# A change to a kernel

A Trainium2 kernel in raw Bass. Each change is traced through the code before it is run; then its result is given, and at the end why.

## The inputs

From the reference program:

~~~python
D_MODEL = 1024
BATCH = 1
SEQ = 512
DEPTH = 2
CHUNK = 64
N_MIXERS = 2
N_A_LAYERS = (DEPTH + 1) // 2
N_B_LAYERS = DEPTH // 2
SGU_CHUNK = 2 * CHUNK
SGU_HALF = D_MODEL
SGU_GROUPS = 16
SGU_GROUP_DIM = SGU_HALF // SGU_GROUPS
RWKV_HEAD_DIM = 64
RWKV_HEADS = D_MODEL // RWKV_HEAD_DIM
DECAY_LORA = 64
AAA_LORA = 64
GATE_LORA = 160
GN_EPS = 64e-5
N_SHIFT_MIX = 6
FFN_DIM = 2816
CONV_WIDTH = 3
RMS_EPS = 1e-6
DEPTH_2 = 1
GRID_W = 64
WIN_H_MAX = 8
WIN_W = 16
ATTN_HEADS = 8
ATTN_HEAD_DIM = 64
ATTN_WIDTH = ATTN_HEADS * ATTN_HEAD_DIM
DN_HEADS = 4
DN_HEAD_DIM = 128
DN_WIDTH = DN_HEADS * DN_HEAD_DIM
DN_CONV = 5
DN_CHUNK = 64
D_MIX = ATTN_WIDTH + DN_WIDTH
IN_COLS = 3 * ATTN_WIDTH + 4 * DN_WIDTH + 4 * DN_HEADS
N_GROUPS = 8
EXPERTS_PER_GROUP = 8
N_EXPERTS = N_GROUPS * EXPERTS_PER_GROUP
TOP_K_IN_GROUP = 2
D_EXPERT = D_MODEL // 4
MOE_BLOCK = 256
EPS = 1e-6
_drawn_inputs = setup_inputs
def setup_inputs(seed=0):
    out = dict(first_inputs(seed))
    for name, value in second_inputs(seed + 1).items():
        if name != "x":
            out[name + "_2"] = value
    return out
def setup_inputs(seed=0):
    import zlib
    import numpy as np
    out = dict(_drawn_inputs(seed))
    spreads = {}
    factors = {'sgu_g_v': 3.198,
     'rwkv_w1': 8.0,
     'rwkv_w2': 8.0,
     'rwkv_a1': 8.0,
     'rwkv_a2': 8.0,
     'rwkv_ln_b': 2.775,
     'ln1_g_2': 3.812,
     'attn_q_norm_g_2': 7.062,
     'attn_k_norm_g_2': 7.128,
     'attn_out_norm_g_2': 15.359,
     'dn_out_norm_g_2': 7.665,
     'ln2_g_2': 4.716,
     'router_group_b_2': 22.301,
     'router_expert_b_2': 16.935}
    for name, (base, spread) in spreads.items():
        noise = np.random.default_rng([zlib.crc32(name.encode()), seed]).standard_normal(out[name].shape)
        drawn = base * np.exp(spread * noise) if base else spread * noise
        out[name] = __import__('jax').numpy.asarray(drawn.astype(out[name].dtype))
    for name, factor in factors.items():
        out[name] = (out[name] * factor).astype(out[name].dtype)
    return out
~~~

## The kernel

This version passes the check below. Parts that the changes do not touch are left out, as marked.

~~~python
from contextlib import ExitStack
import numpy as np
import concourse.bass as bass
from concourse import mybir
F32 = mybir.dt.float32
F32R = mybir.dt.float32r
I32 = mybir.dt.int32
BF16 = mybir.dt.bfloat16
ALU = mybir.AluOpType
ACT = mybir.ActivationFunctionType
AX = mybir.AxisListType
MUL, ADD, SUB, MAX, MIN = ALU.mult, ALU.add, ALU.subtract, ALU.max, ALU.min
S = 512
# ... lines 14 to 34 left out
def const_columns():
# ... lines 36 to 38 left out
    for name, n in (("ident", 128), ("ones", 128), ("blk", 128), ("i2", 64), ("up", 128), ("lo", 128), ("eye16", 256),
# ... lines 40 to 45 left out
def constants():
# ... lines 47 to 54 left out
    put("ident", np.eye(128))
# ... lines 56 to 82 left out
        self.board, self.engine, self.sem = board, engine, sem
# ... lines 84 to 140 left out
    def wait_ge(self, sem, value):
        if self.real and self.met.get(sem.num, 0) < value:
            self.met[sem.num] = value
            self.real.wait_ge(sem, value)
# ... lines 145 to 197 left out
class Kit:
# ... lines 199 to 202 left out
        self.ps = ctx.enter_context(nc.psum_tensor("ps", [128, 8, 512], F32))
# ... lines 204 to 224 left out
    def cst(self, name, n, k=0):
        at = self.c[name] + k
        return self.CST[:, at:at + n]
# ... lines 228 to 230 left out
    def mask(self, name, n):
        return self.cst(name, 64).rearrange("p (a j) -> p a j", a=1).to_broadcast([128, n, 64])
    def memory(self):
        self.CST, self.PRM, at = self.lay(FIRST, ("cst", [128, self.c["n"]]), ("prm", [128, self.pc["n"]]))
# ... lines 235 to 370 left out
        self.before = {}
# ... lines 372 to 399 left out
    def signals(self):
# ... lines 401 to 428 left out
        (self.w_low, self.x_low, self.sumsq, self.normed, self.dve_out, self.conv, self.dve_mix, self.dve_scale, self.dve_solve,
         self.dve_diag, self.dve_recur, self.dve_group, self.dve_attn, self.dve_delta, self.dve_route, self.dve_expert) = (
            s(x, "DVE") for x in ("w_low", "x_low", "sumsq", "normed", "dve_out", "conv", "dve_mix", "dve_scale", "dve_solve",
                                  "dve_diag", "dve_recur", "dve_group", "dve_attn", "dve_delta", "dve_route", "dve_expert"))
# ... lines 433 to 459 left out
def gemm_pe(K, e, name, stage, nm, x_high, x_low, mt=2, at=0, ready=None, begin=0, between=None):
    use = K.u[stage if begin == 0 else f"{stage}{begin}"] - begin
# ... lines 462 to 485 left out
    for ch in chunks:
# ... lines 487 to 519 left out
def norm_pe(K, e, stage):
# ... lines 521 to 524 left out
    e.matmul(K.ps[:, u % 8], K.cst("ones", 128), K.T[0], start=True, stop=True).then_inc(*K.norm_sum.mark(stage))
# ... lines 526 to 533 left out
def x_high_act(K, e, stage, k, x, token, high, free=()):
# ... lines 535 to 566 left out
def norm_in_place_dve(K, e, stage, gain, gk, free=()):
# ... lines 568 to 625 left out
def last_norms_pe(K, e):
    for stage, room in (("n_ln1", K.T[0]), ("n_fin", K.T[4])):
# ... lines 628 to 631 left out
        e.matmul(K.ps[:, u % 8], K.cst("ones", 128), room, start=True, stop=True).then_inc(*K.norm_sum.mark(stage))
# ... lines 633 to 655 left out
def sgu_sp(K, e):
# ... lines 657 to 663 left out
    e.dma_start(K.CST[:, :], A["consts"]).then_inc(*K.const_in.landing("consts"))
# ... lines 665 to 687 left out
def first_norms_pe(K, e):
# ... lines 689 to 691 left out
    for n in range(4):
        last = e.matmul(K.ps[:, u % 8, n:n + 1], K.T[0][:, 128 * n:128 * n + 128], K.cst("ones", 1), start=True, stop=True)
    last.then_inc(*K.norm_sum.mark("n_col"))
    u = K.u["n_mix0"]
    e.matmul(K.ps[:, u % 8], K.cst("ones", 128), K.T[0], start=True, stop=True).then_inc(*K.norm_sum.mark("n_mix0"))
# ... lines 697 to 735 left out
    e.activation(K.T[5], rows, ACT.Ln, bias=K.prm("eps"), scale=1.0 / D).then_inc(*K.rstd.mark("n_mix0", "ln"))
# ... lines 737 to 739 left out
    e.activation(K.T[5], K.T[5], ACT.Exp, scale=-0.5).then_inc(*K.rstd.mark("n_mix0", "r"))
    for ch in range(4):
# ... lines 742 to 782 left out
    for ch in range(4):
# ... lines 784 to 837 left out
    gemm_pe(K, e, up, up, 2, K.XHA, K.XLA, ready=f"open{l}", between=lambda K, e: norm_pe(K, e, f"n_ffn{l}"))
# ... lines 839 to 981 left out
def project_pe(K, e):
# ... lines 983 to 987 left out
    for j in range(KT):
# ... lines 989 to 992 left out
        e.matmul(K.ps[:, u % 8], K.cst("blk", 128), K.AR[:, 0, j], start=True, stop=True).then_inc(*K.gemm_sum.mark("kk", j))
# ... lines 994 to 1006 left out
    for m in range(0, KT, 2):
        gemm_pe(K, e, "rwkv_v", "turn5", 2, *pair_of(K, 5), begin=m)
        for j in (m, m + 1):
# ... lines 1010 to 1013 left out
            e.matmul(K.ps[:, u % 8], K.cst("blk", 128), bonus_room(K, j), start=True, stop=True).then_inc(*K.scale_sum.mark(j))
# ... lines 1015 to 1177 left out
def values_pe(K, e):
    e.wait_ge(*K.act_out("turn5", KT - 1))
    for i in range(8):
# ... lines 1181 to 1183 left out
        for q in range(4):
            last = e.transpose(K.ps[:, i % 4, 128 * q:128 * q + 128], K.VF[:, 4 * half + q, 128 * n:128 * n + 128], K.cst("ident", 128))
# ... lines 1186 to 1237 left out
def diagonal_pool(K, e, name, T, TT, n0, free):
# ... lines 1239 to 1243 left out
    e.tensor_copy(X[:, 0].rearrange("p i j -> p (i j)"), K.cst("eye16", 256)).then_inc(*K.pool_solve.mark(name, "eye"))
# ... lines 1245 to 1267 left out
    e.tensor_copy(X[:, 1], X[:, 0].rearrange("p i j -> p j i")).then_inc(*K.dve_diag.mark(name, "both"))
# ... lines 1269 to 1307 left out
def solve_pool(K, e, q):
# ... lines 1309 to 1318 left out
    e.tensor_copy(X[:, 0].rearrange("p i j -> p (i j)"), K.cst("eye16", 256)).then_inc(*K.pool_solve.mark(name, "eye"))
# ... lines 1320 to 1327 left out
    for i in range(2):
        for l in (4, 5):
            M = K.T[2 * i + l - 4].rearrange("p (a j) -> p a j", j=64)
            e.tensor_tensor(M, MT[:, 8 * i:8 * i + 8], K.cst("up", 64, 64 * (l - 4)).rearrange("p (a j) -> p a j", a=1).to_broadcast(
                [128, 8, 64]), MUL).then_inc(*K.pool_solve.mark(q, "masked", i, l))
def front_pe(K, e, q):
# ... lines 1334 to 1354 left out
    for c in range(2):
        for jl in range(2):
            b = take()
            for n in range(4):
                f = 128 * n + 64 * c
                for left, p in ((K.KB, 64 * c), (K.B, 64 - 64 * c)):
                    last = e.matmul(K.ps[p:p + 64, b, 128 * n:128 * n + 128], left[:, 2 * q + jl, f:f + 64], K.cst("ident", 128),
# ... lines 1362 to 1379 left out
def front_act(K, e, q):
# ... lines 1381 to 1404 left out
    if q == 3:
        e.wait_ge(*K.dve_recur(0, "rh", 7))
# ... lines 1407 to 1441 left out
        e.tensor_tensor(pr, FB[:, i:i + 1, js].to_broadcast([128, n, n]), X[:, 0, js, js].rearrange("p j c -> p c j"), MUL).then_inc(
            *K.dve_diag.mark(name, n, "product"))
        e.wait_ge(*K.dve_diag(name, n, "product"))
        e.tensor_reduce(X[:, 0, i, js], pr, AX.X, ADD).then_inc(*K.dve_diag.mark(name, n, "sum"))
        if n % 2 == 0:
            yield
    e.wait_ge(*K.dve_diag(name, 15, "sum"))
    e.tensor_copy(X[:, 1], X[:, 0].rearrange("p i j -> p j i")).then_inc(*K.dve_diag.mark(name, "both"))
    yield from nothing(5)
def back_pe(K, e, q):
    TT = set_of(K, q)["TT"]
    v = 0
    def take():
        nonlocal v
        for t in solve_emptied(K, f"b{q}", v):
            e.wait_ge(*t)
        v += 1
        return solve_bank(f"b{q}", v - 1)
    e.wait_ge(*K.inv_in[f"rw{q}"](f"rw{q}", 7, 1))
    for l in (4, 5):
        for i in range(2):
            b = take()
            o = K.ps[:, b].rearrange("p (a j) -> p a j", j=64)
            M = K.T[2 * i + l - 4].rearrange("p (a j) -> p a j", j=64)
            e.wait_ge(*K.pool_solve(q, "masked", i, l))
            if l == 5:
                e.wait_ge(*K.dve_solve(q, 4, i, "TT"))
            for a in range(8):
                for h in (0, 64):
                    last = e.matmul(o[h:h + 64, a], M[h:h + 64, a], K.TN[h:h + 64, 8 * i + a], start=True, stop=True)
            last.then_inc(*K.solve_sum.mark(q, l, i, "Z"))
            yield
        for i in range(2):
            e.wait_ge(*K.act_solve(q, l, i, "Z"))
            for name, left, right in (("T", TT, K.ZZ), ("TT", K.ZZ, TT)):
                if l == 5 and name == "T":
                    continue
                b = take()
                o = K.ps[:, b].rearrange("p (a j) -> p a j", j=64)
                for a in range(8):
                    for h in (0, 64):
                        last = e.matmul(o[h:h + 64, a], left[h:h + 64, 8 * i + a], right[h:h + 64, 8 * i + a], start=True, stop=True)
                last.then_inc(*K.solve_sum.mark(q, l, i, name))
                yield
    yield from nothing(2)
def back_act(K, e, q):
    for l in (4, 5):
        for i in range(2):
            v = (0 if l == 4 else 6) + i
            e.wait_ge(*K.solve_sum(q, l, i, "Z"))
            e.activation(K.ZZ[:, 8 * i:8 * i + 8], K.ps[:, solve_bank(f"b{q}", v)].rearrange("p (a j) -> p a j", j=64), ACT.Copy).then_inc(
                *K.act_solve.mark(q, l, i, "Z"))
            K.board.empty(("solve", SOLVE_AT[f"b{q}"] + v), K.act_solve(q, l, i, "Z"))
            yield
        yield from nothing(4)
def back_dve(K, e, q):
    TT = set_of(K, q)["TT"]
    for l in (4, 5):
        yield from nothing(2)
        for i in range(2):
            names = ("T", "TT") if l == 4 else ("TT",)
            yield from nothing(len(names) - 1)
            for k, name in enumerate(names):
                v = 2 + 2 * i + k if l == 4 else 8 + i
                e.wait_ge(*K.solve_sum(q, l, i, names[-1]))
                X = (K.TN if name == "T" else TT)[:, 8 * i:8 * i + 8]
                if l == 5:
                    e.wait_ge(*K.dve_solve(q, 4, i, "TT"))
                e.tensor_tensor(X, K.ps[:, solve_bank(f"b{q}", v)].rearrange("p (a j) -> p a j", j=64), X, ADD).then_inc(
                    *K.dve_solve.mark(q, l, i, name))
                K.board.empty(("solve", SOLVE_AT[f"b{q}"] + v), K.dve_solve(q, l, i, name))
            yield
    yield from nothing(2)
def abreast(*stretches):
    left = list(stretches)
    while left:
        for g in list(left):
            try:
                next(g)
            except StopIteration:
# ... lines 1522 to 1527 stand in the diff
    for t in K.board.all_at("recur", q):
        e.wait_ge(*t)
    e.wait_ge(*K.dve_solve(q, 5, 1, "TT"))
    e.wait_ge(*K.act_solve(q, "akv", 1))
    for ch in range(8):
        n, c = ch // 2, ch % 2
        P_ = slice(64 - 64 * c, 128 - 64 * c)
        f = 64 * ch
        e.wait_ge(*(K.dve_recur(q, "st", ch - 1) if ch else K.dve_recur(q, "zero")))
        for par in range(2):
            r = slice(64 * par, 64 * par + 64)
            for jl in range(2):
                j = 2 * q + jl
# ... lines 1541 to 1546 stand in the diff
            for jl in range(2):
                hl = 2 * jl + par
# ... lines 1549 to 1554 stand in the diff
        if ch:
            e.wait_ge(*K.dve_recur(q, "y", ch - 1))
        for par in range(2):
            r = slice(64 * par, 64 * par + 64)
            for jl in range(2):
                e.matmul(K.ps[r, 3, 64 * jl:64 * jl + 64], turned_keys(K, q, c)[:, n, 128 * jl + 64 * par:128 * jl + 64 * par + 64],
                         K.VU[:, c, par, jl], start=True, stop=True)
        for par in range(2):
            r = slice(64 * par, 64 * par + 64)
            for jl in range(2):
# ... lines 1565 to 1570 stand in the diff
    def values(ch):
        p = slice(64 * (ch % 2), 64 * (ch % 2) + 64)
        if ch > 1:
            e.wait_ge(*K.recur_sum(q, ch - 2, "s"))
        elif q:
            e.wait_ge(*K.recur_sum(q - 1, 7, "s"))
        e.activation(K.VU[p, ch % 2], K.VT[p, ch // 2, 256 * q:256 * q + 256].rearrange("p (j a v) -> p a j v", j=2, a=2),
                     ACT.Copy).then_inc(*K.act_recur.mark(q, "v", ch))
    for t in K.board.all_at("recur", q):
        e.wait_ge(*t)
    values(0)
    for ch in range(8):
        c = ch % 2
        P_ = slice(64 - 64 * c, 128 - 64 * c)
        if ch < 7:
            values(ch + 1)
        yield
        e.wait_ge(*K.recur_sum(q, ch, "u"))
        e.activation(K.VU[P_, c], K.ps[P_, 2, 0:256].rearrange("p (a j v) -> p a j v", a=2, j=2), ACT.Copy).then_inc(
            *K.act_recur.mark(q, "u", ch))
        yield
        yield
def recur_dve(K, e, q):
    z = set_of(K, q)
    K.board.point("DVE", "recur", q)
    for t in K.board.all_at("recur", q):
        e.wait_ge(*t)
    e.memset(K.ST[:, :, :], 0.0).then_inc(*K.dve_recur.mark(q, "zero"))
    for ch in range(8):
        n, c = ch // 2, ch % 2
        P_ = slice(64 - 64 * c, 128 - 64 * c)
        e.wait_ge(*K.recur_sum(q, ch, "a"))
        e.tensor_tensor(K.RH[P_], K.ps[P_, 0:2, 0:128].rearrange("p a (j v) -> p a j v", j=2),
                        z["AKV"][P_, n].rearrange("p (a j v) -> p a j v", a=2, j=2), ADD).then_inc(*K.dve_recur.mark(q, "rh", ch))
        if ch:
            e.wait_ge(*K.dve_recur(q, "y", ch - 1))
        for par in range(2):
            e.tensor_copy(K.Y1[64 * par:64 * par + 64], K.ps[64 * par:64 * par + 64, par, 256:384].rearrange("p (j v) -> p j v", j=2)).then_inc(
                *K.dve_recur.mark(q, "y1", ch, par))
        yield
        yield
        e.wait_ge(*K.recur_sum(q, ch, "s"))
        e.tensor_tensor(K.ST[:, :, :], K.ST[:, :, :], K.ps[:, 3, 0:128].rearrange("p (j v) -> p j v", j=2), ADD).then_inc(
            *K.dve_recur.mark(q, "sum", ch))
        e.wait_ge(*K.dve_recur(q, "sum", ch))
        e.tensor_tensor(K.ST[:, :, :], K.ST[:, :, :], K.PC[:, 2 * q:2 * q + 2, ch:ch + 1].to_broadcast([128, 2, 64]), MUL).then_inc(
            *K.dve_recur.mark(q, "st", ch))
        e.tensor_tensor(K.AR[:, 1, 2 * q:2 * q + 2, 64 * ch:64 * ch + 64], K.ps[:, 3, 128:256].rearrange("p (j v) -> p j v", j=2),
                        K.Y1[:, :, :], ADD).then_inc(*K.dve_recur.mark(q, "y", ch))
        yield
def group_bank(K, js, i):
    if 6 in js:
        return (K.u["late_groups"] + i) % 8
    return 4 + (i + (6 if 3 in js else 0)) % 4
def group_room(K, js, i):
    return K.T[i + (3 if 3 in js else 0)]
def group_emptied(K, js, i):
    g = i + (6 if 3 in js else 0)
    if 6 in js:
        return []
    if g < 4:
        return K.board.emptied(("solve", SOLVE_AT["end"] - 4 + g))
    first, i = EARLY_GROUPS[(g - 4) // 6], (g - 4) % 6
    return [K.dve_group(first[i], "centred") if i < 3 else K.act_group(first[i - 3], "ln")]
def group_pe(K, e, js):
    w = len(js)
    K.board.point("PE", "group", js[0])
    for i, j in enumerate(js):
        for t in group_emptied(K, js, i):
            e.wait_ge(*t)
        e.wait_ge(*K.dve_recur(j // 2, "y", 7))
        e.matmul(K.ps[:, group_bank(K, js, i)], K.cst("blk", 128), K.AR[:, 1, j], start=True, stop=True).then_inc(*K.group_sum.mark(j, "mean"))
    yield
    yield
    for i, j in enumerate(js):
        for t in group_emptied(K, js, w + i):
            e.wait_ge(*t)
        e.wait_ge(*K.act_group(j, "square"))
        e.matmul(K.ps[:, group_bank(K, js, w + i)], K.cst("blk", 128), group_room(K, js, i), start=True, stop=True).then_inc(
            *K.group_sum.mark(j, "var"))
# ... lines 1651 to 1872 left out
def squares_pe(K, e, name, of):
    for m in range(8):
# ... lines 1875 to 1878 left out
        e.matmul(K.ps[:, u % 8], K.cst(of, 128), square_room(K, name, m), start=True, stop=True).then_inc(*K.norm_sum.mark(name, m))
def layer2_pe(K, e):
# ... lines 1881 to 1891 left out
    for n in range(4):
        last = e.transpose(K.ps[:, u % 8, 16 * n:16 * n + 16], ab_room(K)[:, 128 * n:128 * n + 128], K.cst("ident", 128)[0:16, 0:16])
# ... lines 1894 to 1903 left out
    e.matmul(K.ps[:, b, 0:16], K.cst("cumf", 128), GG[:, 0:16], start=True, stop=True)
    e.matmul(K.ps[:, b, 16:32], K.cst("cumb", 128), GG[:, 16:32], start=True, stop=True)
    e.matmul(K.ps[:, b, 32:64], K.cst("blk", 128), GG, start=True, stop=True)
    e.matmul(K.ps[:, b, 64:96], K.cst("half", 128), GG, start=True, stop=True)
    e.matmul(K.ps[:, b, 96:128], K.cst("half", 128, 128), GG, start=True, stop=True).then_inc(*K.delta_sum.mark("decay"))
# ... lines 1909 to 2107 left out
def inside_pe(K, e):
    for n in range(4):
        for d in range(2):
# ... lines 2111 to 2124 left out
            for h in range(4):
                last = e.matmul(K.ps[:, 4, 64 * h:64 * h + 64], K.GT[:, x % 2, h], K.cst("i2", 64), start=True, stop=True)
# ... lines 2127 to 2138 left out
def inside_dve(K, e):
    for n in range(4):
        o = K.ps[:, 5].rearrange("p (h a j) -> p h a j", h=4, a=2)
        for d in range(2):
# ... lines 2143 to 2149 left out
            e.tensor_tensor(K.GT[:, x % 2], K.cst("blk", 128).rearrange("p (a j) -> p a j", a=1).to_broadcast([128, 4, 128]),
# ... lines 2151 to 2177 left out
def attention_pe(K, e):
# ... lines 2179 to 2188 left out
    def turn(i):
# ... lines 2190 to 2192 left out
        for k in range(4):
            last = e.transpose(K.ps[:, 6, 128 * k:128 * k + 128], K.PM[i % 2][:, 128 * k:128 * k + 128], K.cst("ident", 128))
# ... lines 2195 to 2207 left out
    def rows(b):
# ... lines 2209 to 2211 left out
        for k in range(4):
            last = e.transpose(K.ps[:, 6, 128 * k:128 * k + 128], K.AO[:, 128 * k:128 * k + 128], K.cst("ident", 128))
# ... lines 2214 to 2327 left out
def delta_pe(K, e):
# ... lines 2329 to 2335 left out
    ident = K.cst("ident", 128)
    for n in range(4):
        b = take("dn_vk", 2 * n)
        for h in range(4):
            last = e.transpose(K.ps[:, b, 128 * h:128 * h + 128], K.DV[:, h, 128 * n:128 * n + 128], ident)
        last.then_inc(*K.delta_sum.mark("v", n))
        b = take("dn_vk", 2 * n + 1)
        for h in range(4):
            last = e.transpose(K.ps[:, b, 128 * h:128 * h + 128], K.KQ[:, 0, h, 128 * n:128 * n + 128], ident)
        last.then_inc(*K.delta_sum.mark("k", n))
    for d in range(2):
        for h in range(4):
            b = take("dn_q", 4 * d + h)
            for n in range(4):
                last = e.matmul(K.ps[:, b, 128 * n:128 * n + 128], K.sc["EG"][:, d, n, h:h + 1].to_broadcast([128, 128]), ident,
# ... lines 2351 to 2411 left out
        for d, (ch, n, hf, p) in enumerate(geo):
# ... lines 2413 to 2433 left out
        ch = s if d == 0 else 7 - s
# ... lines 2435 to 2470 left out
        for d, (ch, n, hf, p) in enumerate(chunks_of(s)):
# ... lines 2472 to 2519 left out
        for d, (ch, n, hf, p) in enumerate(geo):
# ... lines 2521 to 2526 left out
        for d, (ch, n, hf, p) in enumerate(geo):
# ... lines 2528 to 2537 left out
def delta_pool(K, e):
    for t in K.board.all_at("attended"):
        e.wait_ge(*t)
    for d in range(2):
        for l in (4, 5):
            for i in (2 * d, 2 * d + 1):
                e.tensor_tensor(masked_room(K, i, l), K.MM[:, 8 * i:8 * i + 8],
                                K.cst("up" if d else "lo", 64, 64 * (l - 4)).rearrange("p (a j) -> p a j", a=1).to_broadcast([128, 8, 64]),
# ... lines 2546 to 2560 left out
        for d, (ch, n, hf, p) in enumerate(chunks_of(s)):
# ... lines 2562 to 2571 left out
def out2_pe(K, e):
    for t in K.board.all_at("delta"):
        e.wait_ge(*t)
    for h in range(4):
        u = K.u["sq_oo"] + h
        e.wait_ge(*K.square("sq_oo", h))
        e.matmul(K.ps[:, u % 8], K.cst("ones", 128), K.T[h], start=True, stop=True).then_inc(*K.norm_sum.mark("sq_oo", h))
# ... lines 2579 to 2595 left out
        e.activation(K.T[h], K.T[h], ACT.Exp, scale=-0.5).then_inc(*K.rstd.mark("sq_oo", h, "r"))
# ... lines 2597 to 2623 left out
def along(K, name, n):
    return K.cst(name, n).rearrange("p (a j) -> p a j", a=1).to_broadcast([128, 4, n])
TOKS = [(n, half, x) for n in range(4) for half in range(2) for x in ("H", "XN")]
def route_pe(K, e):
# ... lines 2628 to 2637 left out
    for i, (n, half, x) in enumerate(TOKS):
# ... lines 2639 to 2641 left out
        for q in range(4):
            last = e.transpose(K.ps[:, u % 8, 128 * q:128 * q + 128], (K.H if x == "H" else K.XN)[:, 4 * half + q, 128 * n:128 * n + 128],
                               K.cst("ident", 128))
# ... lines 2645 to 2651 left out
    for n in range(4):
        for m in range(n):
            e.matmul(K.ps[:, b, 64 * n:64 * n + 64], K.cst("ones", 128), mm[:, m], start=m == 0, stop=False)
        e.matmul(K.ps[:, b, 64 * n:64 * n + 64], K.cst("tri", 128), mm[:, n], start=n == 0, stop=True)
    for m in range(4):
        last = e.matmul(K.ps[:, b, 256:320], K.cst("ones", 128), mm[:, m], start=m == 0, stop=m == 3)
# ... lines 2658 to 2685 left out
def route_dve(K, e):
# ... lines 2687 to 2743 left out
    e.tensor_tensor_scan(cum[:, :], K.cst("ones", 64), ob[:, :], 0.0, MUL, ADD).then_inc(*mark("cum"))
# ... lines 2745 to 2747 left out
    for s in range(2):
# ... lines 2749 to 2782 left out
        e.tensor_tensor(o[:, :, :], o[:, :, :], over(K.cst("pair", 4, 4 * s), 2 * NP), MUL).then_inc(*mark("slots", s))
# ... lines 2784 to 2798 left out
    e.tensor_tensor(ovf[:, :, :], cum[:, :].rearrange("p (a j) -> p a j", a=1).to_broadcast([128, NOV, 64]),
                    K.cst("iota16", NOV).rearrange("p (j a) -> p j a", a=1).to_broadcast([128, NOV, 64]), ALU.is_le).then_inc(*mark("over", 0))
# ... lines 2801 to 2825 left out
def load_gate_up(K, e, i, index=None):
# ... lines 2827 to 2836 left out
def load_down(K, e, i, index=None, counted=True):
# ... lines 2838 to 2867 left out
def turn_pe(K, e, q):
    v = K.XG[q % 3][:, :].rearrange("p (f k) -> p k f", k=KT)
    e.wait_ge(*gathered(K, q))
    for half in range(2):
# ... lines 2872 to 2875 left out
        for k in range(4):
            last = e.transpose(K.ps[:, 2 + half, 128 * k:128 * k + 128], v[:, 4 * half + k], K.cst("ident", 128))
# ... lines 2878 to 2917 left out
def turn_hidden_pe(K, e, q):
# ... lines 2919 to 2924 left out
    for j in range(2):
        last = e.transpose(K.ps[:, 2, 128 * j:128 * j + 128], v[:, j], K.cst("ident", 128))
# ... lines 2927 to 2961 left out
    before = {s: s.n for s in K.board.signals}
# ... lines 2963 to 2965 left out
def over_the_counts(K, e, engine, body, last=None):
# ... lines 2967 to 3002 left out
        K.regs[engine] = e.real.value_load(K.OVI[0:1, NOV:NOV + 1], min_val=0, max_val=NOV)
# ... lines 3004 to 3193 left out
        K = Kit(nc, ctx, A, out)
        K.skipped, K.regs, K.index = {}, {}, {}
# ... lines 3196 to 3327 left out
~~~

## The check

Each version is built for the chip and then run in the instruction-level simulator with its race detector on. The run must end, and the outputs must be finite and agree with the reference within bounds. A version can fail by a data race, a semaphore race, a deadlock, NaN or inf, wrong values, a read of memory that it has not written, or a refusal by the build. The simulator fills memory that was never written with NaN and refuses most reads of bytes that still belong to an earlier tile. The race detector takes semaphore waits and drains, with what follows from them, as order. Queue order serves between TensorE's matmuls and transposes, except in the row-tile case below; on another engine it does not order a compute instruction's write after an earlier compute instruction's read, whatever the distance. It also counts as data races, when nothing orders them, two engines on one PSUM bank and 32-partition quadrant, reads included; two matmuls from different row tiles of one tiling mode into one bank and quadrant; and two Pool instructions in which different Q7 cores both read or both write the same 16 partitions, the cores being counted from each operand's start partition. A wait on an engine's compute instruction covers its earlier compute instructions. Most reads of SBUF or PSUM bytes last written under another tensor's name are refused, padding included.

## Change 1, to the kernel above

~~~diff
--- before.py
+++ after.py
@@ -1522,6 +1522,8 @@
                 left.remove(g)
         if left:
             yield
+def between_pe(K, e, n):
+    e.matmul(K.ps[:, 3, 256:256 + n], K.cst("ident", 128), K.CST[:, 0:n], start=True, stop=True)
 def recur_pe(K, e, q):
     z = set_of(K, q)
     K.board.point("PE", "recur", q)
@@ -1541,6 +1543,7 @@
                 e.matmul(K.ps[P_, par, 64 * jl:64 * jl + 64], K.AR[r, 0, j, f:f + 64], K.ST[r, jl], start=True, stop=True)
                 last = e.matmul(K.ps[r, par, 256 + 64 * jl:256 + 64 * jl + 64], K.ST[r, jl], K.AR[r, 1, j, f:f + 64], start=True, stop=True)
         last.then_inc(*K.recur_sum.mark(q, ch, "a"))
+        between_pe(K, e, 128)
         yield
         e.wait_ge(*K.dve_recur(q, "rh", ch))
         for par in range(2):
@@ -1549,6 +1552,7 @@
                 last = e.matmul(K.ps[P_, 2, 128 * par + 64 * jl:128 * par + 64 * jl + 64], z["TT"][P_, 4 * hl + n], K.RH[P_, par, jl],
                                 start=True, stop=True)
         last.then_inc(*K.recur_sum.mark(q, ch, "u"))
+        between_pe(K, e, 128)
         yield
         e.wait_ge(*K.act_recur(q, "u", ch))
         e.wait_ge(*K.act_recur(q, "v", ch))
@@ -1565,6 +1569,7 @@
                 it = 4 * (2 * jl + par) + n
                 last = e.matmul(K.ps[r, 3, 128 + 64 * jl:192 + 64 * jl], K.VU[:, c, par, jl], z["RKB"][:, it, c], start=True, stop=True)
         last.then_inc(*K.recur_sum.mark(q, ch, "s"))
+        between_pe(K, e, 256)
         yield
 def recur_act(K, e, q):
     K.board.point("ACT", "recur", q)
~~~

### Trace

1. The diff, hunk by hunk.
- Hunk 1 adds `between_pe`: one matmul into `K.ps[:, 3, 256:256 + n]`, stationary `K.cst("ident", 128)`, moving `K.CST[:, 0:n]`, `start=True, stop=True`, with no wait and no increment.
- Hunk 2 calls it with n=128 after the mark `recur_sum(q, ch, "a")`: bank 3, columns 256:384, partitions 0 to 127.
- Hunk 3 calls it with n=128 after the mark `"u"`: the same region.
- Hunk 4 calls it with n=256 after the mark `"s"`: bank 3, columns 256:512, partitions 0 to 127.

2. Operands. The output ends at column 512, inside one bank of `[128, 8, 512]`. Both inputs are SBUF views of `K.CST`. The columns `ident` 128, `ones` 128 and `blk` 128 come first, so `CST[:, 0:256]` is in bounds. The DMA `e.dma_start(K.CST[:, :], A["consts"])` writes all of it, and PE has already read `K.cst("ones", 128)` in `first_norms_pe`. No SBUF space and no semaphore count changes.

3. Can `start=True` spoil a sum in bank 3? The Trainium skill, page "PSUM — Partial Sum Buffer", states that a first matmul clears the written-bits of the bank on its quadrants and leaves the data. Every printed recurrence matmul into bank 3 has `start=True, stop=True`, so each overwrites its own columns. The real results lie in columns 0:128 and 128:256, and the new writes begin at 256. The values stay intact.

4. Who else touches bank 3? In `recur_dve`, after `e.wait_ge(*K.recur_sum(q, ch, "s"))`, VectorE reads `K.ps[:, 3, 0:128]` (mark `"sum"`), multiplies `K.ST` (mark `"st"`), then reads `K.ps[:, 3, 128:256]` (mark `"y"`). Both reads span all four quadrants. The same skill page states that two engines on one bank and quadrant collide even at disjoint columns, and the check counts this as a data race.

5. Hunk 2, ch=0. PE has waited on `all_at("recur", q)` and `dve_recur(q, "zero")`. For q above 0, `recur_dve` places its `point` ahead of its own work. What a point marks is defined in lines that are left out, so nothing is concluded for this trip. No VectorE read of bank 3 in this q can come earlier, since those wait on `"s"`, a later matmul.

6. Hunk 3, ch=0. PE has waited on `dve_recur(q, "rh", 0)`. The first bank 3 read of this q waits on `"s"` of ch=0, which PE issues after this write, and queue order serves between TensorE instructions. The VectorE side is closed. For ch=1 to 7, the wait on `"rh"` of ch covers the earlier VectorE `"y"` of ch-1, so it is closed there too. ScalarE at this time reads bank 2 only: `K.ps[P_, 2, 0:256]`.

7. Hunk 4, ch=0. The order on PE is the last `z["RKB"]` matmul carrying the `"s"` increment, then the new matmul into bank 3, columns 256:512, partitions 0 to 127. Is the new write ordered against VectorE's read of `K.ps[:, 3, 0:128]`? VectorE waits on `"s"`, which is attached to the matmul before the new one, so the wait does not cover it. In the other direction, PE waits on nothing between the mark and `between_pe`; its last VectorE wait was `"rh"` of ch=0, which precedes `"sum"`. Neither order exists. A TensorE write and a VectorE read meet on bank 3, all four quadrants. The pair recurs at ch=4 and ch=7, and for every q.

8. Hunk 2, ch=1 to 7. PE waits `dve_recur(q, "st", ch - 1)`, which covers `"sum"` but not the later `"y"` read of `K.ps[:, 3, 128:256]`. The wait `e.wait_ge(*K.dve_recur(q, "y", ch - 1))` stands further down, before the key matmuls. So the new write after `"a"` of ch=1 is unordered with `"y"` of ch=0, a second conflict on bank 3.

9. Row tiles. The new matmul contracts over 128 rows. Its bank 3 neighbours use `K.VU[:, c, par, jl]`, also all 128 partitions. The 64-row matmuls before hunks 2 and 3 write banks 0, 1 and 2. No two row tiles of one mode meet in bank 3.

10. Deadlock. No wait is added, and the `yield` count in `recur_pe` is unchanged, so its interleaving stays as it was.

11. Weighing. The build should accept the operands, and values are unaffected in the simulator. The missing order in step 7 follows from the printed lines and holds on every schedule, first at q=0, ch=0; step 8 follows one chunk later. The forecast is a data race, a PSUM bank conflict between the filler matmul and VectorE's reads of bank 3.

Verdict before the run: it fails with a data race (chance of passing: 4 in 100).

### Result

The version failed with a data race.

~~~text
PsumBankConflict: PSUM bank conflict (core 0): DVE READ(ps) and the earlier PE WRITE(ps) both use PSUM bank 3, partitions 0-31, and nothing orders them: the earlier instruction is PE instruction #3638 and engine DVE is only synchronized with PE instructions through #3637.
Prior Instruction I-4289 :  PE Matmult out=[dt.float32@ps_set+1792:[[4096, 128], [1, 256]]] in=[dt.float32@cst_49_set:[[2032, 128], [1, 256]], dt.float32@cst_49_set:[[2032, 128], [1, 128]]] start_tensor_calc=True stop_tensor_calc=True tile_size=(128, 128) tile_position=(0, 0) 
Current Instruction I-13296 : DVE TensorTensor wait:S[recur_sum]>=3 out=[dt.float32@ST_111_set:[[128, 128], [1, 128]]] in=[dt.float32@ST_111_set:[[128, 128], [1, 128]], dt.float32@ps_set+1536:[[4096, 128], [1, 128]]] op=AluOpType.add  update:S[dve_recur]++1
~~~

## Trying a fix

Step 7 found this: PE #3638 is the 256-column filler behind #3637, whose `"s"` count I-13296 awaits before reading bank 3. Step 8's filler has the same slip. A repair needs a bank without pending reads: bank 2, since `act_recur(q, "u", ch)` was awaited, without extra waits.

~~~diff
--- before.py
+++ after.py
@@ -1523,6 +1523,6 @@
         if left:
             yield
-def between_pe(K, e, n):
-    e.matmul(K.ps[:, 3, 256:256 + n], K.cst("ident", 128), K.CST[:, 0:n], start=True, stop=True)
+def between_pe(K, e, n, b):
+    e.matmul(K.ps[:, b, 256:256 + n], K.cst("ident", 128), K.CST[:, 0:n], start=True, stop=True)
 def recur_pe(K, e, q):
     z = set_of(K, q)
@@ -1544,5 +1544,5 @@
                 last = e.matmul(K.ps[r, par, 256 + 64 * jl:256 + 64 * jl + 64], K.ST[r, jl], K.AR[r, 1, j, f:f + 64], start=True, stop=True)
         last.then_inc(*K.recur_sum.mark(q, ch, "a"))
-        between_pe(K, e, 128)
+        between_pe(K, e, 128, 2)
         yield
         e.wait_ge(*K.dve_recur(q, "rh", ch))
@@ -1553,5 +1553,5 @@
                                 start=True, stop=True)
         last.then_inc(*K.recur_sum.mark(q, ch, "u"))
-        between_pe(K, e, 128)
+        between_pe(K, e, 128, 3)
         yield
         e.wait_ge(*K.act_recur(q, "u", ch))
@@ -1570,5 +1570,5 @@
                 last = e.matmul(K.ps[r, 3, 128 + 64 * jl:192 + 64 * jl], K.VU[:, c, par, jl], z["RKB"][:, it, c], start=True, stop=True)
         last.then_inc(*K.recur_sum.mark(q, ch, "s"))
-        between_pe(K, e, 256)
+        between_pe(K, e, 256, 2)
         yield
 def recur_act(K, e, q):
~~~

After `"s"` and the next `"a"`, ScalarE's bank 2 read is already awaited, and its next one waits for a later `"u"`. After `"u"`, bank 3 is free because `"rh"` covers the earlier `"y"`. Results keep columns 0:256. The new risk is a 128-row matmul beside 64-row ones in bank 2, though their tiling modes differ, and other users of bank 2 in left-out lines at the first chunk. A pass is likely. Chance of passing: 85 in 100.

The patched version passed the check.

The run confirms that the two fillers in bank 2 and the one left in bank 3 are ordered, and that the forecast's worry about mixed row modes in bank 2 did not come true in the check; the patched version was not run on a chip. The patch cures the fault, adds no wait and keeps all three fillers. A change of bank is not the only repair: a filler issued after the `"rh"` wait and before the `"s"` matmul could stay in bank 3, since the wait on `"s"` would cover it (not run). The move after `"a"` was not tested alone. Other users of bank 2 rest on left-out lines.

## Why change 1 failed

The deciding rule is in the check and in the Trainium skill, "PSUM — Partial Sum Buffer": two engines on one bank and quadrant must be ordered, even at disjoint columns. In the original kernel the same read was safe because the `"s"` matmul was the last write of `recur_pe` to bank 3 until, in the next chunk, PE waited on `dve_recur(q, "y", ch - 1)`.

By that page an overlap on a chip raises `PSUM_COLLISION` and can give the reader wrong data for `K.ST` (not run).

The trace in hindsight. The forecast of the trace was right, and step 7 decided it.

Step 5 left the meaning of `point` open; the run reported nothing earlier than this pair. Step 6's "reads bank 2 only" holds for `recur_act`; other interleaved ScalarE work rests on left-out lines. Step 8's second conflict, the filler after `"a"` against the `"y"` read, was not run alone, and PE waits in other interleaved stretches were not checked. The patched version does not have it: that filler becomes `between_pe(K, e, 128, 2)`, outside bank 3.

To carry over. When a matmul is added right after the one that carries a semaphore increment, check whether the engine released by that increment reads or writes the same PSUM bank and quadrant. Check also the accesses that other engines may still have pending there. Each must be ordered before the new matmul or after it; unused columns of that bank give no protection.
